# A change to a kernel

A Trainium2 kernel in raw Bass. Each change is traced through the code before it is run; then its result is given, and at the end why.

## The inputs

From the reference program:

~~~python
D_MODEL = 1024
BATCH = 1
SEQ = 128
DEPTH = 1
DEC_BATCH = 1
DEC_SEQ = 1024
PAST_LEN = 256
GRID_W = 64
MIX_WIDTH = D_MODEL
HG_WIDTH = MIX_WIDTH // 2
HG_HEAD_DIM = 128
HG_HEADS = HG_WIDTH // HG_HEAD_DIM
ATT_WIDTH = MIX_WIDTH - HG_WIDTH
HEAD_DIM = 64
N_HEADS = ATT_WIDTH // HEAD_DIM
N_KV_HEADS = 2
KV_WIDTH = N_KV_HEADS * HEAD_DIM
IN_WIDTH = 5 * HG_WIDTH + ATT_WIDTH + 2 * KV_WIDTH
D_FF = 128 * ((8 * D_MODEL // 3 + 127) // 128)
CHUNK = 16
Q_BLOCK = 128
ROPE_THETA = 10000.0
N_MOD = 9
ALPHA = (2.0 * DEPTH) ** 0.25
BETA = (8.0 * DEPTH) ** -0.25
LN_EPS = 1e-6
RMS_EPS = 1e-6
f32 = jnp.float32
kernel_name = "hymba_hgrn2_gqa_macaron_deepnorm_prefix_dit_step"
_drawn_inputs = setup_inputs
def setup_inputs(seed: int = 0) -> dict:
    key = jax.random.key(seed)
    ks = jax.random.split(key, 24)
    nrm = lambda k, shape, scale: scale * jax.random.normal(k, shape, f32)
    d = D_MODEL
    col_scale = jnp.ones((IN_WIDTH,), f32)
    col_scale = col_scale.at[HG_WIDTH:2 * HG_WIDTH].set(BETA).at[IN_WIDTH - KV_WIDTH:].set(BETA)
    return {
        "x_prompt": nrm(ks[0], (BATCH, SEQ, d), 1.0),
        "x_sample": nrm(ks[1], (DEC_BATCH, DEC_SEQ, d), 1.0),
        "cache_k": nrm(ks[2], (DEC_BATCH, DEPTH, PAST_LEN, N_KV_HEADS, HEAD_DIM), 1.0),
        "cache_v": nrm(ks[3], (DEC_BATCH, DEPTH, PAST_LEN, N_KV_HEADS, HEAD_DIM), 0.5),
        "state_hgrn_fwd": nrm(ks[4], (DEC_BATCH, DEPTH, HG_HEADS, HG_HEAD_DIM, HG_HEAD_DIM), 0.5),
        "state_hgrn_bwd": nrm(ks[5], (DEC_BATCH, DEPTH, HG_HEADS, HG_HEAD_DIM, HG_HEAD_DIM), 0.5),
        "c": nrm(ks[6], (DEC_BATCH, d), 1.0),
        "c_ctx": nrm(ks[7], (d,), 1.0),
        "w_mod": nrm(ks[8], (DEPTH, d, N_MOD * d), 0.5 * d ** -0.5),
        "b_mod": nrm(ks[9], (DEPTH, N_MOD * d), 0.02),
        "w_ffn1_in": nrm(ks[10], (DEPTH, d, 2 * D_FF), BETA * d ** -0.5),
        "w_ffn1_out": nrm(ks[11], (DEPTH, D_FF, d), BETA * D_FF ** -0.5),
        "w_ffn2_in": nrm(ks[12], (DEPTH, d, 2 * D_FF), BETA * d ** -0.5),
        "w_ffn2_out": nrm(ks[13], (DEPTH, D_FF, d), BETA * D_FF ** -0.5),
        "w_in": nrm(ks[14], (DEPTH, d, IN_WIDTH), d ** -0.5) * col_scale,
        "w_out": nrm(ks[15], (DEPTH, MIX_WIDTH, d), BETA * MIX_WIDTH ** -0.5),
        "q_norm_g": 1.0 + nrm(ks[16], (DEPTH, HEAD_DIM), 0.05),
        "k_norm_g": 1.0 + nrm(ks[17], (DEPTH, HEAD_DIM), 0.05),
        "hg_norm_g": 1.0 + nrm(ks[18], (DEPTH, HG_WIDTH), 0.05),
        "lb_logits_fwd": nrm(ks[19], (DEPTH + 1, HG_WIDTH), 0.5),
        "lb_logits_bwd": nrm(ks[20], (DEPTH + 1, HG_WIDTH), 0.5),
        "ln_g": 1.0 + nrm(ks[21], (DEPTH, 3, d), 0.05),
        "ln_b": nrm(ks[22], (DEPTH, 3, d), 0.02),
    }
def setup_inputs(seed=0):
    import zlib
    import numpy as np
    out = dict(_drawn_inputs(seed))
    spreads = {}
    factors = {'cache_k': 8.0,
     'cache_v': 8.0,
     'state_hgrn_fwd': 8.0,
     'state_hgrn_bwd': 8.0,
     'w_ffn1_in': 3.286,
     'w_ffn1_out': 3.288,
     'w_ffn2_in': 3.384,
     'w_ffn2_out': 3.376,
     'q_norm_g': 8.0,
     'hg_norm_g': 8.0}
    for name, (base, spread) in spreads.items():
        noise = np.random.default_rng([zlib.crc32(name.encode()), seed]).standard_normal(out[name].shape)
        drawn = base * np.exp(spread * noise) if base else spread * noise
        out[name] = __import__('jax').numpy.asarray(drawn.astype(out[name].dtype))
    for name, factor in factors.items():
        out[name] = (out[name] * factor).astype(out[name].dtype)
    return out
~~~

## The kernel

This version passes the check below. Parts that the changes do not touch are left out, as marked.

~~~python
from contextlib import ExitStack
import numpy as np
import concourse.bass as bass
from concourse import mybir
ALU = mybir.AluOpType
ACT = mybir.ActivationFunctionType
F32 = mybir.dt.float32
F16 = mybir.dt.float16
F32R = mybir.dt.float32r
I32 = mybir.dt.int32
AX_X = mybir.AxisListType.X
P = 128
D = 1024
KT = D // P
N_LAT, N_CTX = 1024, 128
TOK = N_LAT + N_CTX
NT = TOK // P
CTX_T = N_LAT // P
CH = 384
NCH = TOK // CH
TPC = CH // P
FF = 2816
NB = FF // P
GB = 2
NG = NB // GB
HGW = 512
HGH = 4
NH, NKV, DH = 8, 2, 64
QW, KVW = NH * DH, NKV * DH
IN_W = 5 * HGW + QW + 2 * KVW
PAST = 256
GRID_W = 64
N_MOD = 9
ALPHA = 2.0 ** 0.25
EPS = 1e-6
EXPONENT = 0x7F800000
FULL = 2.0 ** -14
TINY = 1e-30
SCAN = 32
NSC = TOK // SCAN
LSC = N_LAT // SCAN
C_BMOD, C_LNG, C_LNB, C_C, C_CCTX, C_LBF, C_LBB, C_HGN, C_END = 0, 72, 96, 120, 128, 136, 144, 152, 156
# ... lines 43 to 48 stand in the diff
        self.nc, self.at = nc, base
    def __call__(self, name, shape, dt=F32):
        size = int(np.prod(shape[1:])) * (2 if dt == F16 else 4)
        t = self.nc.alloc_sbuf_tensor_at(name, shape, dt, offset=self.at)
        self.at += (size + 31) // 32 * 32
        assert self.at <= self.nc.sbuf_usable_end, (name, self.at, self.nc.sbuf_usable_end)
        return t
class Chain:
    def __init__(self, eng, sem):
        self.eng, self.sem, self.n = eng, sem, 0
    def __call__(self, ins):
        self.n += 1
        ins.then_inc(self.sem, 1)
        self.eng.wait_ge(self.sem, self.n)
class LoopChain(Chain):
    def begin(self, i, per, before=0):
        self.per, self.n, self.base = per, 0, i * per + before
    def __call__(self, ins):
        self.n += 1
        ins.then_inc(self.sem, 1)
        self.eng.wait_ge(self.sem, self.base + self.n)
    def end(self):
        assert self.n == self.per, self.n
def power_of_two(nc, link, bound, q, s):
    link(nc.vector.tensor_scalar(q.bitcast(I32), bound.bitcast(I32), EXPONENT, None, ALU.bitwise_and))
    link(nc.vector.tensor_scalar(q, q, TINY, FULL, ALU.max, ALU.mult))
    link(nc.vector.reciprocal(s, q))
def spread_max(nc, K, out, column):
    return nc.tensor.matmul(out, column.broadcast_to([P, P]), K.ident[:], start=True, stop=True)
def largest(nc, out, x):
    return nc.vector.tensor_reduce(out, x, AX_X, ALU.max, apply_absolute_value=True)
class Feed:
    def __init__(self, K, ctx, nc, tag, src, tmp, banks, scale_i, shift_i, chunks=((0, 3), (3, 6), (6, 9))):
        self.K, self.nc, self.src, self.tmp, self.banks = K, nc, src, tmp, banks
        self.scale_i, self.shift_i, self.chunks = scale_i, shift_i, chunks
        sem = lambda n: K.semaphore(f"{tag}_{n}")
        self.turned, self.affine, self.hi, self.lo = sem("turned"), sem("affine"), sem("feed_hi"), sem("feed_lo")
    def turn_piece(self, pe, c, k):
        n, nb = c * KT + k, len(self.banks)
        if n >= nb:
            pe.wait_ge(self.affine, n - nb + 1)
        for j, t in enumerate(range(*self.chunks[c])):
            last = self.nc.tensor.transpose(self.banks[n % nb][:, j * P:(j + 1) * P],
                                            self.src[:, t, k * P:(k + 1) * P], self.K.ident[:])
        last.then_inc(self.turned, 1)
    def turn(self, pe, wait_chunk):
        for c in range(len(self.chunks)):
            wait_chunk(c)
            for k in range(KT):
                self.turn_piece(pe, c, k)
    def scale_pieces(self, act, c, *pieces):
        K, nc, nb = self.K, self.nc, len(self.banks)
        a0, wide = self.chunks[c][0] * P, (self.chunks[c][1] - self.chunks[c][0]) * P
        cuts = [(0, wide, 0)] if self.chunks[c][1] < NT else [(0, wide - P, 0), (wide - P, wide, 1)]
        for k in pieces:
            n = c * KT + k
            act.wait_ge(self.turned, n + 1)
            if n >= 2:
                act.wait_ge(self.lo, n - 1)
            for a, b, v in cuts:
                last = nc.scalar.activation(self.tmp[n % 2][:, a:b], self.banks[n % nb][:, a:b], ACT.Identity,
                                            bias=K.mod[:, self.shift_i * KT + k, v:v + 1],
                                            scale=K.mod[:, self.scale_i * KT + k, v:v + 1])
            last.then_inc(self.affine, 1)
            act.wait_ge(self.affine, n + 1)
            nc.scalar.activation(K.A[0][:, k, a0:a0 + wide], self.tmp[n % 2][:, 0:wide], ACT.Copy).then_inc(self.hi, 1)
    def scale(self, act, chunks=None):
        for c in range(len(self.chunks)) if chunks is None else chunks:
            self.scale_pieces(act, c, *range(KT))
    def rest_pieces(self, dve, c, *pieces):
        K, nc = self.K, self.nc
        a0, wide = self.chunks[c][0] * P, (self.chunks[c][1] - self.chunks[c][0]) * P
# ... lines 121 to 127 left out
class Modulation:
# ... lines 129 to 133 left out
    def __init__(self, K, nc, place, banks):
        self.K, self.nc = K, nc
        sem = lambda n: K.semaphore(f"mod_{n}")
# ... lines 137 to 202 left out
    def constants(self, gp):
        nc, K = self.nc, self.K
        link = Chain(gp, self.picked)
# ... lines 206 to 364 left out
class Projections:
    CHUNKS = ((0, 1), (1, 3), (3, 6), (6, 9))
    W, NP, NH10 = 256, 3, NH + NKV
    def __init__(self, K, nc, place, banks, ring_at, odd_at, out_at):
        self.K, self.nc = K, nc
        W, NP, NH10 = self.W, self.NP, self.NH10
        sem = lambda n: K.semaphore(f"qkv_{n}")
# ... lines 372 to 389 left out
        self.raw_in, self.w_max, self.w_spread, self.w_scale, self.w_hi, self.w_lo = (
            sem(n) for n in ("w_loaded", "w_max", "w_max_spread", "w_scaled", "w_hi", "w_lo"))
# ... lines 392 to 408 left out
    def load_residuals(self, sp):
        sp.wait_ge(self.w_lo, 1)
# ... lines 411 to 414 left out
    def store(self, sp, old_h_read):
# ... lines 416 to 423 left out
        sp.dma_start(K.new_v, K.V[:, CTX_T, :]).then_inc(self.cached, 16)
        sp.wait_ge(self.roped, NT)
        sp.dma_start(K.new_k, K.QK[:, CTX_T, QW:]).then_inc(self.cached, 16)
# ... lines 427 to 433 left out
    def tensor(self, pe, down_tile):
# ... lines 435 to 439 left out
        def project(t, *parts):
            pe.wait_ge(feed.lo, KT * (self.chunk(t) + 1))
            for m in parts:
                u = t * self.NP + m
                if t == 0:
                    pe.wait_ge(self.w_lo, m + 1)
# ... lines 446 to 542 left out
    def weights_lo(self, dve):
        for m in range(self.NP):
            dve.wait_ge(self.w_hi, m + 1)
            self.nc.vector.scalar_tensor_tensor(self.w[m][1][:], self.raw[m][:], self.ws[:, m:m + 1], self.w[m][0][:],
                                                ALU.mult, ALU.subtract).then_inc(self.w_lo, 1)
    def start(self, dve):
        self.link = Chain(dve, self.chain)
    def bracket(self, dve, t):
# ... lines 551 to 554 left out
        self.link(nc.vector.tensor_tensor(Y[:, t, :], Y[:, t, :], self.gate[:, int(t == CTX_T), :], ALU.mult))
        nc.vector.scalar_tensor_tensor(Y[:, t, :], self.xs[t % 2][:], ALPHA, Y[:, t, :], ALU.mult, ALU.add).then_inc(self.res_used, 1)
    def vector(self, dve, py, hq, y_ready, y_added, done):
        nc, K, Y, feed, link, NH10 = self.nc, self.K, self.K.Y, self.feed, self.link, self.NH10
        def gated(t):
            part, v = self.part[t % 2], int(t == CTX_T)
# ... lines 561 to 652 left out
    def pool(self, gp):
        nc = self.nc
        link = Chain(gp, self.pchain)
        link(nc.gpsimd.memset(self.half[:], -0.5))
        def norm_root(t):
            gp.wait_ge(self.bn, t + 1)
            link(nc.gpsimd.tensor_scalar(self.rs[:, t:t + 1], self.mv[:, t, 1:2], EPS, None, ALU.add))
            nc.gpsimd.tensor_tensor(self.rs[:, t:t + 1], self.rs[:, t:t + 1], self.half[:, 0:1], ALU.pow).then_inc(self.rstd, 1)
        def qk_root(t):
            gp.wait_ge(self.summed, t + 1)
# ... lines 663 to 674 left out
class MixOut:
    def __init__(self, K, nc, place, banks, w_at, row_at, feed_at, res_at):
        self.K, self.nc = K, nc
        sem = lambda n: K.semaphore(f"mixout_{n}")
# ... lines 679 to 692 left out
        self.py, self.o_spread_to = banks[4:7], banks[0][:, 0:P]
# ... lines 694 to 697 left out
        self.w_hi, self.w_lo, self.o_hi, self.o_lo, self.y_ready, self.y_taken = (
            sem(n) for n in ("w_hi", "w_lo", "o_hi", "o_lo", "y_ready", "y_taken"))
# ... lines 700 to 708 left out
    def load_late(self, sp):
        K = self.K
        sp.wait_ge(self.w_lo, KT)
# ... lines 712 to 717 left out
    def tensor(self, pe, win_spread):
# ... lines 719 to 736 left out
        for k in range(KT):
            pe.wait_ge(self.w_lo, k + 1)
# ... lines 739 to 775 left out
    def splits(self, dve):
# ... lines 777 to 780 left out
        def w_rest(k):
            dve.wait_ge(self.w_hi, k + 1)
            nc.vector.scalar_tensor_tensor(self.w[1][:, k, :], self.raw[k][:], self.ws[:, k:k + 1], self.w[0][:, k, :],
                                           ALU.mult, ALU.subtract).then_inc(self.w_lo, 1)
# ... lines 785 to 805 left out
    def gated(self, dve, t, *halves):
        for half in halves:
            u, cols = 2 * t + half, slice(half * 512, (half + 1) * 512)
            dve.wait_ge(self.y_ready, u + 1)
            self.nc.vector.scalar_tensor_tensor(self.K.Y[:, t, cols], self.py[u % 3], self.oq[:], self.gate[:, int(t == CTX_T), cols],
# ... lines 811 to 876 left out
    def pool(self, gp):
        nc, link = self.nc, Chain(gp, self.pchain)
        link(nc.gpsimd.memset(self.half[:], -0.5))
        for t in range(NT):
            gp.wait_ge(self.bn, t + 1)
            link(nc.gpsimd.tensor_scalar(self.rs[:, t:t + 1], self.mv[:, t, 1:2], EPS, None, ALU.add))
            nc.gpsimd.tensor_tensor(self.rs[:, t:t + 1], self.rs[:, t:t + 1], self.half[:], ALU.pow).then_inc(self.rstd, 1)
class Ending:
    def __init__(self, K, nc, tag, place, ln_i, gate_i, out_dst):
        self.K, self.nc, self.ln_i, self.gate_i, self.out_dst = K, nc, ln_i, gate_i, out_dst
        sem = lambda n: K.semaphore(f"{tag}_{n}")
# ... lines 888 to 912 left out
    def pool(self, gp):
        nc = self.nc
        link = Chain(gp, self.pchain)
        link(nc.gpsimd.memset(self.half[:], -0.5))
        for t in range(NT):
            gp.wait_ge(self.bn, t + 1)
# ... lines 919 to 943 left out
def ffn_phase(nc, K, place, banks, tag, w_in, w_out, unit_i, first=False, out_dst=None):
    with ExitStack() as ctx:
        sem = lambda n: K.semaphore(f"{tag}_{n}")
# ... lines 947 to 971 left out
        pa, pu, py = banks[0:2], banks[2:4], banks[4:7]
# ... lines 973 to 1083 left out
        def _(pe):
# ... lines 1085 to 1114 left out
            def down_tile(i, t, bank_free=None):
                pe.wait_ge(h_lo, i * UPG + GB * (t // TPC + 1))
                for half in range(2):
# ... lines 1118 to 1122 left out
                    for b in range(GB):
                        for a, w in PASSES:
                            last = nc.tensor.matmul(py[m % 3], h[a][:, b, t * P:(t + 1) * P],
                                                    wout[w][:, b, 0 if mod else int(t == CTX_T), half * 512:(half + 1) * 512],
# ... lines 1127 to 1573 left out
                late.rest_pieces(dve, 0, 6, 7)
                win_max(2, 0, 1)
                mix.affine(dve, 2)
                product(0, 0, 0, 1, n=2)
                mix.affine(dve, 3, 4)
                product(0, 0, 0, 2, n=3)
                win_scale(2, 0)
                win_lo(2, 0)
                wout_scale(0)
                product(0, 0, 1, 1, n=4)
                wout_lo(0)
                mix.affine(dve, 5)
                product(0, 0, 1, 2, n=5)
                hidden_max(0)
                win_max(3, 1, 1)
                link.at = link.n
                per = 26
                link.begin(1, per, link.at - per)
                group(1, 1, 1, rows=True)
                link.end()
                with dve.Fori(2, NG - 1, 2) as i:
                    link.begin(i, per, link.at - per)
                    group(i, 0, i)
                    link.end()
                    link.begin(i + 1, per, link.at - per)
                    group(i + 1, 1, i + 1)
                    link.end()
                link.begin(NG - 1, per, link.at - per)
                last_group(NG - 1)
            if mod:
                hidden_scale(NG - 1, last=True)
                hidden_lo(NG - 1, 0)
                qkv.vector(dve, py, hq[:], y_ready, y_added, (NG - 1) * HPG)
        @block.gpsimd
        def _(gp):
            if mod:
                mod.constants(gp)
                qkv.pool(gp)
            else:
                mix.pool(gp)
                end.pool(gp)
def attention_phase(nc, K, place, banks):
    HPK = NH // NKV
    with ExitStack() as ctx:
        sem = lambda n: K.semaphore(f"att_{n}")
        NKT = 2 + NT
        LATK = 2 + CTX_T
        SC = DH ** -0.5
        NPT = 6
        NU = NT * NKV
        ks = [place(f"k_stack_{kv}", [P, NKT * P], F32R) for kv in range(NKV)]
        vs = place("v_hi_lo", [P, NKT, NKV, 2, DH], F32R)
        qT = [[place(f"qT_{i}_{x}", [P, HPK * P], F32R) for x in ("hi", "lo")] for i in range(2)]
        spare = Plan(nc, K.o_at)
        pr = [[(spare if i == 0 and s < 3 else place)(f"probs_{i}_{s}", [P, LATK * P]) for s in range(HPK)] for i in range(2)]
        assert spare.at <= K.o_at + 4 * HGH * TOK
        pt = [[place(f"probsT_{i}_{x}", [P, HPK * P], F32R) for x in ("hi", "lo")] for i in range(NPT)]
        ck, cv = place("cache_k_rows", [P, 2, KVW]), place("cache_v_rows", [P, 2, KVW])
        low = place("score_min", [P, 2, HPK])
        rsum, rinv = place("prob_sums", [P, 2, HPK]), place("prob_sum_inverse", [P, 2, HPK])
        lowh, rrow, osum = (place(n, [DH, HPK * P]) for n in ("pv_low_half", "inverse_rows", "pv_sum"))
        kk = [place(f"k_twice_{kv}", [P, NKT, 2, DH]) for kv in range(NKV)]
        qq = [place(f"q_twice_{i}", [P, HPK, 2, DH]) for i in range(2)]
        S5 = K.score_banks
        T = [banks[5], banks[6]]
        OB = banks[7]
        cache_in, q_twice, v_hi, v_lo, turned, hi, lo, rows = (
            sem(n) for n in ("cache_in", "q_twice", "v_hi", "v_lo", "turned", "hi", "lo", "rows_copied"))
        k_twice = [sem(f"k_twice_{kv}") for kv in range(NKV)]
        s_main, s_tail, s_min, ex, inverse = (sem(n) for n in ("scores", "score_tails", "score_min", "exp", "inverse"))
        pv, low_out, added, scaled = sem("pv"), sem("low_copied"), sem("o_added"), sem("o_scaled")
        next_in, next_max = sem("scan_w_loaded"), sem("scan_w_max")
# ... lines 1646 to 1654 stand in the diff
        for u in range(NU):
            order += [("p", u, n) for n in range(min(9, tiles[u]))]
            if u + 2 < NU:
                order.append(("q", u + 2, 0))
            order += [("p", u, n) for n in range(9, tiles[u])]
            order.append(("r", u, 0))
        place_of = {x: i for i, x in enumerate(order)}
        split_at = {x: sum(y[0] != "r" for y in order[:i + 1]) for i, x in enumerate(order)}
        def score_view(u, s):
            if not full(u):
                return S5[:, 1536 * (s % 2):1536 * (s % 2) + P]
            return S5[:, 1280 * (s % 2):1280 * (s % 2) + LATK * P]
        @block.sync
        def _(sp):
            sp.dma_start(ck[:], K.cache_k.rearrange("(t p) h d -> p t (h d)", p=P)).then_inc(cache_in, 16)
            sp.dma_start(cv[:], K.cache_v.rearrange("(t p) h d -> p t (h d)", p=P)).then_inc(cache_in, 16)
            wv = K.w_mix[0].rearrange("(k p) n -> p k n", p=P)
            for b in range(5):
                sp.dma_start(K.scan_raw[:, b], wv[:, :, SCAN_COLS[b]:SCAN_COLS[b] + P]).then_inc(next_in, 16)
        @block.tensor
        def _(pe):
            def bank_of(*x):
                i = place_of[x]
                if i >= 2:
                    kind, u, n = order[i - 2]
                    if kind == "r":
                        pe.wait_ge(rows, u + 1)
                    else:
                        pe.wait_ge(lo, split_at[order[i - 2]])
                return T[i % 2]
            def turn_keys(kv, b):
                if b == 0:
                    pe.wait_ge(k_twice[kv], 2)
                bank = bank_of("k", kv, b)
                for j, kt in enumerate(range(*KB[b])):
                    last = nc.tensor.transpose(bank[:, j * P:(j + 1) * P], kk[kv][:, kt].rearrange("p x d -> p (x d)"), K.ident[:])
                last.then_inc(turned, 1)
            def turn_queries(u):
                if u >= NU:
                    return
                pe.wait_ge(q_twice, u + 1)
                bank = bank_of("q", u, 0)
                for j in range(HPK):
                    last = nc.tensor.transpose(bank[:, j * P:(j + 1) * P], qq[u % 2][:, j].rearrange("p x d -> p (x d)"), K.ident[:])
                last.then_inc(turned, 1)
            def scores(u, s, col, key, width):
                for x in range(2):
                    last = nc.tensor.matmul(S5[:, col:col + width], qT[u % 2][x][:, s * P:(s + 1) * P],
                                            ks[u % NKV][:, key:key + width], start=(x == 0), stop=(x == 1))
                return last
            def main(u, s):
                if not 0 <= u < NU:
                    return
                h = u * HPK + s
                pe.wait_ge(lo, split_at["q", u, 0])
                if h >= 2:
                    pe.wait_ge(ex, h - 1)
                if not full(u):
                    scores(u, s, 1536 * (s % 2), (NKT - 1) * P, P).then_inc(s_main, 1)
                elif s % 2 == 0:
                    scores(u, s, 0, 0, 512)
                    scores(u, s, 512, 512, 512).then_inc(s_main, 1)
                else:
                    scores(u, s, 1536, 256, 512)
                    scores(u, s, 2048, 768, 512).then_inc(s_main, 1)
            def tails(u, pair):
                if not 0 <= u < NU or not full(u):
                    return
                h = u * HPK + 2 * pair
                pe.wait_ge(lo, split_at["q", u, 0])
                if h:
                    pe.wait_ge(ex, h)
                scores(u, 2 * pair, 1024, 1024, 256)
                scores(u, 2 * pair + 1, 1280, 0, 256).then_inc(s_tail, 1)
# ... lines 1729 to 1737 left out
            def values(u, n):
# ... lines 1739 to 1744 left out
                v = vs[:, keys(u)[n], u % NKV].rearrange("p x d -> p (x d)")
# ... lines 1746 to 1802 left out
        def _(act):
            def keys_hi(kv, b):
                i = place_of["k", kv, b]
                c0, wd = KB[b][0] * P, (KB[b][1] - KB[b][0]) * P
                act.wait_ge(turned, i + 1)
                nc.scalar.activation(ks[kv][:, c0:c0 + wd], T[i % 2][:, 0:wd], ACT.Copy).then_inc(hi, 1)
# ... lines 1809 to 1829 left out
                                     scale=-1.0, accum_out=rsum[:, u % 2, s:s + 1]).then_inc(ex, 1)
            def low_half(u):
                act.wait_ge(pv, first[u + 1])
                if u:
                    act.wait_ge(added, u)
                nc.scalar.copy(lowh[:], OB[DH:P, :]).then_inc(low_out, 1)
            nc.scalar.activation(kk[1][:, 2:NKT], K.QK[:, :, QW + DH:QW + 2 * DH].unsqueeze(2).broadcast_to([P, NT, 2, DH]),
                                 ACT.Copy).then_inc(k_twice[1], 1)
            act.wait_ge(cache_in, 32)
            nc.scalar.activation(kk[1][:, 0:2], ck[:, :, DH:2 * DH].unsqueeze(2).broadcast_to([P, 2, 2, DH]), ACT.Copy).then_inc(k_twice[1], 1)
            def copy_rows(u):
                i = place_of["r", u, 0]
                act.wait_ge(turned, i + 1)
                if u:
                    act.wait_ge(scaled, 2 * u)
                nc.scalar.copy(rrow[:], T[i % 2][0:DH, :]).then_inc(rows, 1)
            for b in range(3):
                keys_hi(0, b)
            queries_hi(0)
            keys_hi(1, 0)
            exponents(0, 0)
            keys_hi(1, 1)
            exponents(0, 1)
            keys_hi(1, 2)
            queries_hi(1)
            exponents(0, 2)
            nc.scalar.activation(vs[:, 0:2, :, 0, :], cv[:].rearrange("p t (h d) -> p t h d", h=NKV), ACT.Copy).then_inc(v_hi, 1)
            nc.scalar.activation(vs[:, 2:NKT, :, 0, :], K.V[:].rearrange("p t (h d) -> p t h d", h=NKV), ACT.Copy).then_inc(v_hi, 1)
            exponents(0, 3)
            exponents(1, 0)
            for u in range(NU):
                probs_hi(u, 0)
                probs_hi(u, 1)
                probs_hi(u, 2)
                probs_hi(u, 3)
                exponents(u + 1, 1)
                probs_hi(u, 4)
                probs_hi(u, 5)
                probs_hi(u, 6)
                probs_hi(u, 7)
                exponents(u + 1, 2)
                probs_hi(u, 8)
                queries_hi(u + 2)
                exponents(u + 1, 3)
                probs_hi(u, 9)
                copy_rows(u)
                exponents(u + 2, 0)
                low_half(u)
        @block.vector
        def _(dve):
            def keys_lo(kv, b):
                i = place_of["k", kv, b]
                c0, wd = KB[b][0] * P, (KB[b][1] - KB[b][0]) * P
                dve.wait_ge(hi, split_at["k", kv, b])
                nc.vector.tensor_tensor(ks[kv][DH:P, c0:c0 + wd], T[i % 2][DH:P, 0:wd], ks[kv][DH:P, c0:c0 + wd].bitcast(F32),
                                        ALU.subtract).then_inc(lo, 1)
            def queries_lo(u):
                if u >= NU:
                    return
                i = place_of["q", u, 0]
                dve.wait_ge(hi, split_at["q", u, 0])
                nc.vector.scalar_tensor_tensor(qT[u % 2][1][:], T[i % 2], -SC, qT[u % 2][0][:].bitcast(F32),
                                               ALU.mult, ALU.subtract).then_inc(lo, 1)
            def probs_lo(u, n):
                if n >= tiles[u]:
                    return
                i, g = place_of["p", u, n], first[u] + n
                dve.wait_ge(hi, split_at["p", u, n])
                nc.vector.tensor_tensor(pt[g % NPT][1][:], T[i % 2], pt[g % NPT][0][:].bitcast(F32), ALU.subtract).then_inc(lo, 1)
            def least(u, s):
                if u >= NU:
                    return
                h = u * HPK + s
                dve.wait_ge(s_main, h + 1)
                if full(u):
                    dve.wait_ge(s_tail, 2 * u + s // 2 + 1)
                if s % 2:
                    dve.wait_ge(ex, h)
                nc.vector.tensor_reduce(low[:, u % 2, s:s + 1], score_view(u, s), AX_X, ALU.min).then_inc(s_min, 1)
            def inverses(u):
                if u >= NU:
                    return
                dve.wait_ge(ex, (u + 1) * HPK)
                nc.vector.reciprocal(rinv[:, u % 2, :], rsum[:, u % 2, :]).then_inc(inverse, 1)
            def next_weight_max(b):
                dve.wait_ge(next_in, 16 * 5)
                largest(nc, K.scan_rmax[:, b:b + 1], K.scan_raw[:, b].rearrange("p k n -> p (k n)")).then_inc(next_max, 1)
            def add_halves(u):
                dve.wait_ge(low_out, u + 1)
                if u:
                    dve.wait_ge(scaled, 2 * u)
                nc.vector.tensor_tensor(osum[:], OB[0:DH, :], lowh[:], ALU.add).then_inc(added, 1)
            nc.vector.tensor_copy(kk[0][:, 2:NKT], K.QK[:, :, QW:QW + DH].unsqueeze(2).broadcast_to([P, NT, 2, DH])).then_inc(k_twice[0], 1)
            dve.wait_ge(cache_in, 32)
            nc.vector.tensor_copy(kk[0][:, 0:2], ck[:, :, 0:DH].unsqueeze(2).broadcast_to([P, 2, 2, DH])).then_inc(k_twice[0], 1)
            for b in range(3):
                keys_lo(0, b)
            queries_lo(0)
            keys_lo(1, 0)
            least(0, 0)
            keys_lo(1, 1)
            least(0, 1)
            keys_lo(1, 2)
            queries_lo(1)
            least(0, 2)
            least(0, 3)
            dve.wait_ge(v_hi, 2)
            nc.vector.tensor_tensor(vs[:, 0:2, :, 1, :], cv[:].rearrange("p t (h d) -> p t h d", h=NKV),
                                    vs[:, 0:2, :, 0, :].bitcast(F32), ALU.subtract).then_inc(v_lo, 1)
            nc.vector.tensor_tensor(vs[:, 2:NKT, :, 1, :], K.V[:].rearrange("p t (h d) -> p t h d", h=NKV),
                                    vs[:, 2:NKT, :, 0, :].bitcast(F32), ALU.subtract).then_inc(v_lo, 1)
            inverses(0)
            least(1, 0)
            for u in range(NU):
                probs_lo(u, 0)
                probs_lo(u, 1)
                least(u + 1, 1)
                probs_lo(u, 2)
                probs_lo(u, 3)
                probs_lo(u, 4)
                probs_lo(u, 5)
                least(u + 1, 2)
                probs_lo(u, 6)
                probs_lo(u, 7)
                least(u + 1, 3)
                queries_lo(u + 2)
                probs_lo(u, 8)
                least(u + 2, 0)
                inverses(u + 1)
                probs_lo(u, 9)
                add_halves(u)
                if NU - 7 <= u < NU - 2:
                    next_weight_max(u - NU + 7)
        @block.gpsimd
        def _(gp):
            def double(u):
                if u >= NU:
# ... lines 1967 to 1973 stand in the diff
            double(1)
            for u in range(NU):
                double(u + 2)
# ... lines 1977 to 1983 stand in the diff
                                            heads(osum), heads(rrow), ALU.mult).then_inc(scaled, 1)
                    gp.wait_ge(scaled, 2 * u + par + 1)
def view_chunks(x):
    return x[:].rearrange("p (c s) -> p c s", s=SCAN)
def hgrn_phase(nc, K, place, banks):
    with ExitStack() as ctx:
        sem = lambda n: K.semaphore(f"scan_{n}")
        raw, rmax = K.scan_raw, K.scan_rmax
        W = [[place(f"scan_w_{s}_{x}", [P, KT, P], F16) for x in ("hi", "lo")] for s in range(4)]
        wmax, wq = place("scan_w_max", [P, 5]), place("scan_w_unit", [P, 5])
        ws, winv = ([place(f"scan_w_{n}_{i}", [P, 5]) for i in range(2)] for n in ("scale", "inverse"))
        spread = place("scan_w_max_spread", [P, 5 * P])
        q, acc = place("scan_q", [P, TOK]), place("scan_out", [P, TOK])
        v = [place(f"scan_v_{i}", [P, NT, P]) for i in range(2)]
        vb = place("scan_v_blocks", [P, NT, P // SCAN, P])
        kT = place("ke_turned", [P, 4 * P])
        B = [[place(f"scan_buf_{d}_{i}", [P, TOK]) for i in range(4)] for d in range(2)]
        nb = place("scan_norm", [P, TOK])
        S = place("states", [P, NSC, P])
        am = [place(f"weights_{i}", [P, 4 * P]) for i in range(2)]
        reset = place("scan_reset", [P, CH])
        mask = [place(f"mask_{d}", [P, P]) for d in range(2)]
        ones = place("ones", [P, P])
        zero = place("zero_state", [P, P])
        eps = place("scan_eps", [P, 1])
        init = [place(f"init_state_{d}", [P, P]) for d in range(2)]
        fin = [place(f"final_state_{d}", [P, P]) for d in range(2)]
        sc = [place(f"chunk_sums_{d}", [P, 3, NSC]) for d in range(2)]
        lb = place("lower_bounds", [P, 3, 2, HGH])
        cur = place("head_cols", [P, 6])
        proj, tr, ub, ab, ob = banks[0:3], banks[3], banks[4:6], banks[6], banks[7]
        (raw_in, w_hi, w_lo, acc_p, left, lbs, ready, head) = (
            sem(n) for n in ("w_loaded", "w_hi", "w_lo", "projected", "left_psum", "lb_ready", "consts_ready", "head_cols"))
        (logf, sums, sums_e, dev, e_dev, factors) = (
            sem(n) for n in ("logf", "sums", "sums_exp", "deviation", "deviation_exp", "factors"))
        (kt_s, kb_s, vb_s, a_s, am_s, u_s, st_s, o_s, oe_s) = (
            sem(n) for n in ("ke_turned", "ke_copied", "v_blocks", "weights", "weights_masked", "updates", "states", "out", "out_taken"))
        init_in, fin_s, sq_s, rs_s = (sem(n) for n in ("init_loaded", "final_ready", "squares", "rstd"))
        stored, chain, pchain = sem("states_stored"), sem("chain"), sem("pool_chain")
        mix_in = [sem(f"mixout_w_loaded_{i}") for i in range(3)]
        mix_parts = ((0, 2, 3), (1, 4), (5, 6, 7))
        first_max, w_turned = K.wide[3][:, 0:5 * P], sem("first_w_max_spread")
        w_max, w_stored, w_spread, w_scale = sem("w_max"), sem("w_max_stored"), sem("w_max_loaded"), sem("w_scaled")
        wv = K.w_mix[0].rearrange("(k p) n -> p k n", p=P)
        V_, G_, F0, Q_, F1 = range(5)
        NBLK = 5
        COLS = SCAN_COLS
        COUNT = [NT, NCH, NCH, NCH, NCH]
        SLOT = [0, 1, 2, 3, 1]
        rounds = [[[0, 1, 2, 3], [4, 5, 6, 7], [8]], [[7, 6, 5, 4], [3, 2, 1, 0], [8]]]
        RPH, TPH = 6, 2 * NT
        CPT = P // SCAN
        ring = [(0, b, i) for b in range(NBLK) for i in range(COUNT[b])]
        for h in range(HGH):
            n = h + 1
            parts = [[(n, V_, i) for i in range(3)], [(h - 1, "norm", i) for i in range(NCH)], [(n, V_, i) for i in range(3, NT)],
                     [(n, b, i) for b in (G_, F0, Q_, F1) for i in range(NCH)]]
            ring += [x for part in parts for x in part if (x[1] == "norm" and h) or (x[1] != "norm" and n < HGH)]
        ring += [(HGH - 1, "norm", i) for i in range(NCH)]
        ring_at = {x: i for i, x in enumerate(ring)}
        split_at = [(0, V_), (0, G_), (0, F0), (0, Q_), (0, F1), (1, V_), (1, F0), (1, Q_)]
        for n in range(1, HGH):
            split_at += [(n, G_), (n, F1)] + ([(n + 1, V_), (n + 1, F0), (n + 1, Q_)] if n + 1 < HGH else [])
        split_at = {x: i for i, x in enumerate(split_at)}
        def before(d, c):
            if c == (0, LSC - 1)[d]:
                return init[d][:]
            if c == (LSC, NSC - 1)[d]:
                return zero[:]
            return S[:, c, :]
        def after(d, c):
            if c == (LSC - 1, 0)[d]:
# ... lines 2056 to 2060 left out
        @block.sync
        def _(sp):
            def initial(h):
                for d, src in enumerate((K.state_f, K.state_b)):
                    sp.dma_start(init[d][:], src[bass.ds(h, 1)].rearrange("o k v -> (o k) v")).then_inc(init_in, 16)
            def final(h):
                sp.wait_ge(fin_s, 2 * h + 2)
                for d, dst in enumerate((K.new_f, K.new_b)):
                    sp.dma_start(dst[bass.ds(h, 1)].rearrange("o k v -> (o k) v"), fin[d][:]).then_inc(stored, 16)
            def load(n, b):
                sp.wait_ge(w_lo, split_at[n - 1, b] + 1)
                sp.dma_start(raw[:, b], wv[:, :, COLS[b] + n * P:COLS[b] + (n + 1) * P]).then_inc(raw_in, 16)
            def spread_max(n, late):
                done = 2 * (n - 1) + late
                a, b = (4, 5) if late else (0, 4)
                sp.wait_ge(w_max, done + 1)
                if done:
                    sp.wait_ge(w_spread, 16 * done)
                flat = K.spread[a:b, :].rearrange("j p -> (j p)")
                sp.dma_start(flat.rearrange("(p j) -> p j", j=b - a), rmax[:, a:b]).then_inc(w_stored, 16)
                sp.wait_ge(w_stored, 16 * (done + 1))
                sp.dma_start(spread[:, a * P:b * P], flat.unsqueeze(0).broadcast_to([P, (b - a) * P])).then_inc(w_spread, 16)
            initial(0)
            load(1, V_)
            load(1, G_)
            load(1, F0)
            load(1, Q_)
            spread_max(1, 0)
            load(1, F1)
            spread_max(1, 1)
            def mix_weights(k, part):
                sp.dma_start(K.mix_raw[k][:], K.w_mix_out[0][k * P:(k + 1) * P, :]).then_inc(mix_in[part], 16)
            for h in range(HGH):
                if h == HGH - 2:
                    for part in (0, 1):
                        for b in mix_parts[part]:
                            sp.wait_ge(w_lo, split_at[HGH - 1, b] + 1)
                            mix_weights(b, part)
                if h == HGH - 1:
                    sp.wait_ge(acc_p, ring_at[HGH - 1, F1, NCH - 1] + 1)
                    for k in mix_parts[2]:
                        mix_weights(k, 2)
                if h + 2 < HGH:
                    load(h + 2, V_)
                    load(h + 2, F0)
                    load(h + 2, Q_)
                    load(h + 2, G_)
                    spread_max(h + 2, 0)
                    load(h + 2, F1)
                final(h)
                if h + 1 < HGH:
                    sp.wait_ge(o_s, (h + 1) * RPH + 2)
                    initial(h + 1)
                if h + 2 < HGH:
                    spread_max(h + 2, 1)
            sp.wait_ge(stored, HGH * 32 + 32)
        @block.gpsimd
        def _(gp):
            link = Chain(gp, pchain)
            link(nc.gpsimd.memset(zero[:], 0.0))
            link(nc.gpsimd.memset(ones[:], 1.0))
            link(nc.gpsimd.memset(eps[:], EPS))
            link(nc.gpsimd.memset(reset[:], 1.0))
            link(nc.gpsimd.memset(view_chunks(reset)[:, :, 0:1], 0.0))
            for d in range(2):
                m3 = view_chunks(mask[d])
                link(nc.gpsimd.memset(mask[d][:], 1.0))
                link(nc.gpsimd.affine_select(out=m3, in_=m3, compare_op=ALU.is_ge, fill=0.0, base=0,
                                             pattern=[[-SCAN, CPT], [0, SCAN]], channel_multiplier=1))
                link(nc.gpsimd.affine_select(out=m3, in_=m3, compare_op=ALU.is_ge, fill=0.0, base=SCAN - 1,
                                             pattern=[[SCAN, CPT], [0, SCAN]], channel_multiplier=-1))
                s = (1, -1)[d]
# ... lines 2133 to 2138 stand in the diff
                if h:
                    gp.wait_ge(u_s, h * TPH + 1)
                for t0, t1 in ((0, 4), (4, NT)):
                    for c in range(CPT):
                        rows = slice(c * SCAN, (c + 1) * SCAN)
                        last = nc.gpsimd.tensor_copy(vb[rows, t0:t1, c, :], v[h % 2][rows, t0:t1, :])
                    last.then_inc(vb_s, 1)
        @block.tensor
        def _(pe):
            for b in range(NBLK):
                last = nc.tensor.matmul(first_max[:, b * P:(b + 1) * P], rmax[:, b:b + 1].broadcast_to([P, P]), K.ident[:],
                                        start=True, stop=True)
            last.then_inc(w_turned, 1)
            pe.wait_ge(ready, 1)
            def project(n, b, *units):
                if n >= HGH:
                    return
                for i in units:
                    u = ring_at[n, b, i]
                    if i == 0:
                        pe.wait_ge(w_lo, split_at[n, b] + 1)
                    pe.wait_ge(left, u + 1)
                    w, m = W[SLOT[b]], 0
                    for k in range(KT):
                        for x, y in PASSES:
                            if b == V_:
                                last = nc.tensor.matmul(proj[u % 3][:, 0:P], K.A[x][:, k, i * P:(i + 1) * P], w[y][:, k, :],
                                                        start=(m == 0), stop=(m == 3 * KT - 1))
                            else:
                                last = nc.tensor.matmul(proj[u % 3][:, 0:CH], w[x][:, k, :], K.A[y][:, k, i * CH:(i + 1) * CH],
                                                        start=(m == 0), stop=(m == 3 * KT - 1))
                            m += 1
                    last.then_inc(acc_p, 1)
            def square_sums(h):
                if h < 0:
                    return
                pe.wait_ge(sq_s, h + 1)
                for c in range(NCH):
                    if h == HGH - 1 and c == NCH - 1:
                        pe.wait_ge(sq_s, h + 2)
                    u = ring_at[h, "norm", c]
                    pe.wait_ge(left, u + 1)
                    nc.tensor.matmul(proj[u % 3][:, 0:CH], ones[:], nb[:, c * CH:(c + 1) * CH], start=True, stop=True).then_inc(acc_p, 1)
            def turn(h, d, r):
                R = h * RPH + 3 * d + r
                if r == 0:
                    pe.wait_ge(factors, h * 2 + d + 1)
                pe.wait_ge(kb_s, R + 1)
                for j, t in enumerate(rounds[d][r]):
                    last = nc.tensor.transpose(tr[:, j * P:(j + 1) * P], B[d][0][:, t * P:(t + 1) * P], K.ident[:])
                last.then_inc(kt_s, 1)
            def weights(h, d, r):
                _, Bq, Bi, Bd = B[d]
                pe.wait_ge(am_s, h * RPH + 3 * d + r + 1)
                for j, t in enumerate(rounds[d][r]):
                    last = nc.tensor.matmul(ab[:, j * P:(j + 1) * P], Bd[:, t * P:(t + 1) * P], Bq[:, t * P:(t + 1) * P],
                                            start=True, stop=True)
                last.then_inc(a_s, 1)
            def updates(h, d, r, *js):
                pe.wait_ge(kb_s, h * RPH + 3 * d + r + 2)
                for j in js:
                    t = rounds[d][r][j]
                    p = NT * d + 4 * r + j
                    pe.wait_ge(st_s, h * TPH + p + 1)
                    if d == 0 and (t == 0 or t == 4):
                        pe.wait_ge(vb_s, h * 2 + t // 4 + 1)
                    nc.tensor.matmul(ub[p % 2][:, 0:CPT * P], kT[:, j * P:(j + 1) * P], vb[:, t].rearrange("p c v -> p (c v)"),
                                     start=True, stop=True).then_inc(u_s, 1)
            def outputs(h, d, r):
                _, Bq, Bi, Bd = B[d]
                tiles = rounds[d][r]
                R = h * RPH + 3 * d + r
# ... lines 2211 to 2401 left out
        def _(dve):
# ... lines 2403 to 2407 left out
            def split(n, b):
# ... lines 2409 to 2411 left out
                nc.vector.scalar_tensor_tensor(W[SLOT[b]][1][:], raw[:, b], ws[n % 2][:, b:b + 1], W[SLOT[b]][0][:],
                                               ALU.mult, ALU.subtract).then_inc(w_lo, 1)
# ... lines 2414 to 2620 left out
def program(nc, K):
# ... lines 2622 to 2643 left out
    with ExitStack() as ctx:
# ... lines 2645 to 2651 left out
        K.x_rows = lambda t: K.x_sample[0, t * P:(t + 1) * P, :] if t < CTX_T else K.x_prompt[0]
        K.x1_rows = lambda t: x1[t * P:(t + 1) * P, :]
        y_rows = lambda t: K.y_sample[0, t * P:(t + 1) * P, :] if t < CTX_T else K.y_prompt[0]
# ... lines 2655 to 2665 left out
_OUTS = {"y_prompt": (1, N_CTX, D), "y_sample": (1, N_LAT, D), "new_k": (1, 1, N_CTX, NKV, DH),
         "new_v": (1, 1, N_CTX, NKV, DH), "new_f": (1, 1, HGH, P, P), "new_b": (1, 1, HGH, P, P)}
# ... lines 2668 to 2690 left out
~~~

## The check

Each version is built for the chip and then run in the instruction-level simulator with its race detector on. The run must end, and the outputs must be finite and agree with the reference within bounds. A version can fail by a data race, a semaphore race, a deadlock, NaN or inf, wrong values, a read of memory that it has not written, or a refusal by the build. The simulator fills memory that was never written with NaN and refuses most reads of bytes that still belong to an earlier tile.

## Change 1, to the kernel above

~~~diff
--- before.py
+++ after.py
@@ -43,6 +43,7 @@
 PASSES = ((0, 0), (0, 1), (1, 0))
 SCAN_RAW_AT = 208864
 SCAN_COLS = (HGW, 4 * HGW, 2 * HGW, 0, 3 * HGW)
+QUERY_TILES = (0, 1, 2, 3, 4, 5, 6, CTX_T, 7)
 OPEN_ORDER = ((0, 0), (1, 0), (0, 1), (0, 2), (1, 1), (1, 2))
 class Plan:
     def __init__(self, nc, base):
@@ -1646,9 +1647,11 @@
         block = ctx.enter_context(nc.Block())
         KB = [(0, 4), (4, 8), (8, NKT)]
         def keys(u):
-            return range(LATK) if u < NKV * CTX_T else range(NKT - 1, NKT)
+            return range(LATK) if full(u) else range(NKT - 1, NKT)
+        def tile_of(u):
+            return QUERY_TILES[u // NKV]
         def full(u):
-            return u < NKV * CTX_T
+            return tile_of(u) != CTX_T
         tiles = [len(keys(u)) for u in range(NU)]
         first = [sum(tiles[:u]) for u in range(NU + 1)]
         order = [("k", 0, 0), ("k", 0, 1), ("k", 0, 2), ("q", 0, 0), ("k", 1, 0), ("k", 1, 1), ("k", 1, 2), ("q", 1, 0)]
@@ -1967,7 +1970,7 @@
                     return
                 if u >= 2:
                     gp.wait_ge(turned, place_of["q", u - 2, 0] + 1)
-                t, kv = u // NKV, u % NKV
+                t, kv = tile_of(u), u % NKV
                 q = K.QK[:, t, kv * HPK * DH:(kv + 1) * HPK * DH].rearrange("p (j d) -> p j d", d=DH)
                 nc.gpsimd.tensor_copy(qq[u % 2][:], q.unsqueeze(2).broadcast_to([P, HPK, 2, DH])).then_inc(q_twice, 1)
             double(0)
@@ -1977,7 +1980,7 @@
                 gp.wait_ge(added, u + 1)
                 gp.wait_ge(rows, u + 1)
                 gp.wait_ge(q_twice, min(u + 3, NU))
-                kt0, t = HGH + 2 * (u % NKV), u // NKV
+                kt0, t = HGH + 2 * (u % NKV), tile_of(u)
                 for par in range(2):
                     heads = lambda x: x[:].rearrange("p (a b q) -> p a b q", b=2, q=P)[:, :, par, :]
                     nc.gpsimd.tensor_tensor(K.O[par * DH:(par + 1) * DH, kt0:kt0 + 2, t * P:(t + 1) * P],
@@ -2133,6 +2136,7 @@
                 link(nc.gpsimd.affine_select(out=mask[d][:], in_=mask[d][:], compare_op=ALU.is_ge, fill=0.0, base=0,
                                              pattern=[[s, P]], channel_multiplier=-s))
             gp.sem_inc(ready, 1)
+            gp.wait_ge(w_lo, 4)
             link(nc.gpsimd.memset(vb[:], 0.0))
             for h in range(HGH):
                 gp.wait_ge(left, ring_at[h, V_, NT - 1] + 4)
~~~

### Trace

1. The hunks in order.
   - `QUERY_TILES` is added: 0 to 6, then CTX_T = 8, then 7.
   - `keys`, `full` and the new `tile_of` now go through it. This alters `tiles`, `first`, `order`, `place_of` and `split_at`, and every branch on `full(u)` over `S5`, `s_main`, `s_tail`, `s_min` and `ex`.
   - `double` picks the `K.QK` tile by `tile_of(u)`.
   - The output multiply picks the columns of `K.O` by `tile_of(u)`.
   - In the scan phase Pool waits for `w_lo` ≥ 4 before the memset of `vb`.

2. New shape of the unit list. NU = 9·2 = 18. Units 0 to 13 are tiles 0 to 6 with 10 key tiles each. Units 14 and 15 are the context tile with one key tile. Units 16 and 17 are tile 7 with 10. `first[14]` = 140, `first[16]` = 142, `first[18]` = 162. All nine tiles are covered once, and `u % NKV` still gives the kv head. `full` is defined after `keys` but before the first call of `keys` in `tiles`, so the name resolves.

3. Does the order of PSUM turns through `T` still agree across engines at the short unit? For u = 14, `order` gets ("p",14,0), then ("q",16,0), then ("r",14,0). ACT runs `probs_hi(14, 0)`, skips the later tiles, then `queries_hi(16)`, then `copy_rows(14)`. DVE runs `probs_lo(14, 0)`, then `queries_lo(16)`. The same order holds, and the `split_at` thresholds are derived from the list. PE's own unit loop is left out and is not guessed at.

4. Can score columns collide around the short units? `main(14, 0)` has h = 56 and waits `ex` ≥ 55, then writes columns 0 to 127, bank 0; head 54, the last user of bank 0, has ended. `main(14, 1)` waits `ex` ≥ 56 and writes from column 1536, bank 3, which head 55 has left. Returning to full, `main(16, 0)` has h = 64, waits `ex` ≥ 63, and writes banks 0 and 1, used last by head 62. `tails(16, 0)` waits `ex` ≥ 64 before it writes the shared bank 2. These waits use the head number, and every head increments `ex` once, so the banks hold.

5. Which semaphores count by full units only? `s_main` is incremented in both branches of `main`: once per head, so `s_main` ≥ h + 1 is right. `s_tail` differs. `tails` begins with `if not 0 <= u < NU or not full(u): return`, and its only increment is `scores(u, 2 * pair + 1, 1280, 0, 256).then_inc(s_tail, 1)`, giving two per full unit and none for 14 and 15.

6. The matching wait is in `least`: `dve.wait_ge(s_tail, 2 * u + s // 2 + 1)` under `if full(u)`.
   - First trips: u = 0, s = 0 waits 1; u = 0, s = 2 waits 2. Increments match.
   - Middle: u = 7, s = 0 waits 15, and seven units before it gave 14, so the first tail pair gives 15.
   - Last before the context: u = 13, s = 2 waits 28, which is 14·2.
   - Units 14 and 15 do not wait and do not increment.
   - u = 16, s = 0 waits 33. Earlier units gave 28, and `tails(16, 0)` gives 29. Even with all of units 16 and 17, the total is 16·2 = 32.

   Formerly the short units were 16 and 17, behind every waiting unit, so 2u was the exact count. Now it runs ahead by 4.

7. Could something make up the difference? No printed line outside `tails` increments `s_tail`, and its 16 full units cap it at 32. DVE reaches this wait as `least(u + 2, 0)` in the iteration u = 14. It stops there, so `s_min` for head 64 never comes, and `probs_lo`, `add_halves(14)` and what follows are not issued. Pool then waits at `gp.wait_ge(added, u + 1)` with value 15 for ever.

8. Output addressing: K.O columns `t * P` with t = 8, then 7, lie in tiles kt0 ≥ 4. The `spare` probabilities take 3·1280·4 = 15360 bytes of the first 18432, below tile 4. No overlap arises.

9. `gp.wait_ge(w_lo, 4)`: DVE's `split` increments `w_lo` once per block, and `split_at` lists (0, V), (0, G), (0, F0), (0, Q) first. `ready` is raised before this wait, so PE's wait for `ready` is not held by it. DVE's order in that phase is left out; the phase is not reached anyway.

10. Weighing: tile order, banks and output columns close. The `s_tail` count of 33 against at most 32 is certain on every schedule, and no race was found ahead of it. The forecast is a hang in the attention phase, with DVE stuck in `least(16, 0)`.

Verdict before the run: it deadlocks (chance of passing: 3 in 100).

### Result

The version deadlocked.

~~~text
DeadlockException: Deadlock detected!
simulate(): machine quiescent with 7 timeline(s) still parked — deadlock:
  Core 0: DVE waits for PE, PE waits for DVE.
  The program has branches, so an instruction said to be still to come may never run.
  Core 0: DVE is stuck at I-13280 (TensorReduce, kernel.py:1911): att_score_tails (Sem196) is 29 and must be >= 33. PE I-11617 (Matmult, kernel.py:1705) would add 1, but comes 12 instructions after I-11603, where PE is stuck; 2 more instructions would add to it.
  Core 0: PE is stuck at I-11603 (EventSemaphore, just before kernel.py:1750): att_lo (Sem191) is 164 and must be >= 165. DVE I-13289 (TensorTensor, kernel.py:1901) would add 1, but comes 5 instructions after I-13280, where DVE is stuck; 21 more instructions would add to it.
  Core 0: SP is stuck at I-13546 (EventSemaphore, just after kernel.py:1676): barrier_Pool_Activation_PE_DVE_SP_release (Sem97) is 0 and must be >= 1. PL I-13549 (EventSemaphore, just before kernel.py:2622) would add 4, but comes 19 instructions after I-13506, where PL is stuck; 3 more instructions would add to it.
  Core 0: PL is stuck at I-13506 (EventSemaphore, just before kernel.py:1986): att_o_added (Sem202) is 14 and must be >= 15. DVE I-13285 (TensorTensor, kernel.py:1924) would add 1, but comes 3 instructions after I-13280, where DVE is stuck; 3 more instructions would add to it.
  ... the rest is left out
~~~

## Trying a fix

Steps 5 to 7 found this fault. DVE's stuck `TensorReduce` is `least(16, 0)`: `att_score_tails` is 29, from 14 full units plus the first pair of unit 16, while `2 * u + s // 2 + 1` asks for 33. The wait must count only earlier full units.

~~~diff
--- before.py
+++ after.py
@@ -1906,5 +1906,5 @@
                 dve.wait_ge(s_main, h + 1)
                 if full(u):
-                    dve.wait_ge(s_tail, 2 * u + s // 2 + 1)
+                    dve.wait_ge(s_tail, 2 * sum(full(v) for v in range(u)) + s // 2 + 1)
                 if s % 2:
                     dve.wait_ge(ex, h)
~~~

Units 0 to 13 keep their thresholds; units 16 and 17 now wait for 29 to 32, exactly the increment of the pair they read. The waits on `s_main` and `ex` still count every head. The remaining risk is what the hang hid: PE's left-out unit loop going from a short unit to a full one, and Pool's new wait for `w_lo` in the scan phase against DVE's left-out order. Neither shows a conflict in the printed lines, so a pass is likely. Chance of passing: 88 in 100.

The patched version passed the check.

The run confirms that no wait in the patched version is left unmet and that the outputs agree with the reference; it was not run on a chip. The patch cures the fault: each `s_tail` threshold in `least` equals the count of tail pairs up to the one it reads, so no order is added. Nothing of change 1 is given up, and the printed code shows no second place to mend. The `w_lo` wait was not tested alone.

## Why change 1 failed

A wait for at least a count must ask for no more increments than can be made while it is unmet; a wait for one given increment, where they come in order, asks for the number made up to and including that one. In this code `tails` returns early on `not full(u)`, so only full units count. Before the change the short units stood last, and no later full unit used the index. An unsatisfiable semaphore wait is what the Trainium skill, "Debugging Trainium Hangs", names as a usual cause of a kernel-level hang.

The trace in hindsight. The forecast of a hang in `least(16, 0)` was right, and steps 5 to 7 decided it. Step 4 holds one false phrase: banks 0 and 1 "used last by head 62". Head 62 belongs to short unit 15 and writes only columns 0 to 127, bank 0; bank 1 was last used by head 54. The wait `ex` ≥ 63 covers both, so its finding stands. Step 3 left PE's unit loop open, and step 9 left DVE's order in the scan phase open; the patched version, which keeps the new tile order and the `w_lo` wait, settles them for the simulator.

To carry over. When units that skip an increment come to stand before units that wait for it, recount every wait threshold computed from the unit index against the increments actually made. Guards on both sides do not help if the threshold still counts the skipped units.
